# Two gated attention layers with modulation, residual scaling and layer normalization

A Trainium2 kernel in Tile, and a series of changes to it. Each change is traced through the code, then its result is given.

Each projection multiplies operands that were split into a rounded part and a remainder (`hi`, `lo`), accumulating three products per tile in PSUM. `Weights` loads the entries of `srcs` in list order and splits them, apart from those in `VALUES`, into `whi`/`wlo` tiles, which have four slots per tag, while `att_steps` lays out the first attention layer as rows of score, transpose and value pieces. For each pair of heads, `merge` interleaves those rows with projection pieces: it paces by cost, and an attention piece can demand that a minimum number of fill pieces be traced before it. The gate tile `gA[p]` is written by `gev`, multiplied by the attention sums in `pvA_fn` and stored to `ogd`, from which the output projection reads. Reads and writes of a tile are ordered in the order in which the code traces them, so the order that `merge` chooses decides which write a read sees.

## The inputs

The reference program's inputs, by name, type and shape:

~~~text
x: float32 [1, 1024, 1024]
c: float32 [1, 1024]
ctx: float32 [1, 256, 1024]
c_ctx: float32 [1024]
w_ada: float32 [2, 1024, 3072]
b_ada: float32 [2, 3072]
ln_g: float32 [2, 1024]
ln_b: float32 [2, 1024]
a_w_in: float32 [1, 1024, 2560]
a_w_out: float32 [1, 1024, 1024]
a_sink: float32 [1, 16]
b_w_in: float32 [1, 1024, 4096]
b_w_out: float32 [1, 1024, 1024]
b_rel_bias: float32 [1, 16, 15, 31]
~~~

## The kernel

This version passes the check below. Parts that the changes do not touch are left out, as marked.

~~~python
import math
from contextlib import ExitStack, nullcontext
import ml_dtypes
import numpy as np
import concourse.bass as bass
import concourse.tile as tile
from concourse import bacc, mybir
from concourse.bass_utils import run_bass_kernel_spmd
F32 = mybir.dt.float32
F32R = mybir.dt.float32r
BF16 = mybir.dt.bfloat16
AF = mybir.ActivationFunctionType
ALU = mybir.AluOpType
PSUM = bass.MemoryType.PSUM
DRAM = bass.MemoryType.DRAM
P = 128
D = 1024
S = 1024
C = 256
T = S + C
NH = 16
KT = D // P
ALPHA = math.sqrt(2.0)
EPS = 1e-5
NEG = -1e30
SWAP = [(j + 16) % 32 for j in range(32)]
CHUNKS = ((0, 512), (512, 512), (1024, 256))
AHEAD_A, LIFT_A = 3, 80
AHEAD_B, LIFT_B = 3, 40
BARE_B = 108
GATED_LAST = 1 << 20
SEG = (7, 7, 7, 7, 7, 7, 6, 0)
def f32(ap):
    return ap.bitcast(F32)
class Split:
    def __init__(self, hi, lo):
        self.hi, self.lo = hi, lo
class Tokens:
    def __init__(self, pool, name):
        self.t = [
            [pool.tile([P, KT, n], F32R, tag=f"{x}{c}", bufs=1, name=f"{name}{x}{c}") for c, (_, n) in enumerate(CHUNKS)]
            for x in "hl"
        ]
    def at(self, kt, tok):
        c = min(tok.start // 512, 2)
        return [t[c][:, kt, tok.start - c * 512 : tok.stop - c * 512] for t in self.t]
class OutWeights:
    def __init__(self, pool, name):
        self.pool, self.name, self.t = pool, name, {}
    def half(self, nh):
        self.t[nh] = [self.pool.tile([P, KT, 512], F32R, tag=f"{x}{nh}", bufs=1, name=f"{self.name}{x}{nh}") for x in "hl"]
    def at(self, kt, sl):
        nh, c = sl.start // 512, sl.start // 512 * 512
        return [t[:, kt, sl.start - c : sl.stop - c] for t in self.t[nh]]
def build(tc, i, out):
# ... lines 56 to 59 left out
    def pool(name, side="left", **kw):
        st = ExitStack()
        p = st.enter_context(tc.tile_pool(name=name, bufs=1, side=side, reuse_waits="tile", **kw))
        return p, st
    dr = es.enter_context(tc.tile_pool(name="dr", bufs=1, space=DRAM))
    ps = es.enter_context(tc.tile_pool(name="ps", bufs=1, space=PSUM))
    def psbig(name):
        return ps.tile([P, 1024], F32, tag="big", bufs=2, name=name)
    def psone(name):
        return ps.tile([P, 512], F32, tag="one", bufs=4, name=name)
    cp = es.enter_context(tc.tile_pool(name="cp", bufs=1, side="left"))
    cr, cr_st = pool("cr", "right")
    ident = cp.tile([P, P], F32, name="ident")
    cT = cp.tile([P, KT, 2], F32, name="cT")
    nc.scalar.dma_start(cT, i["cT"])
    bad = cp.tile([P, 64], F32, name="bad")[:, 0:52]
    sel = bad[:, 48:52]
    lnc = cp.tile([P, 2, KT], F32, name="lnc")
    half = cr.tile([P, 1], F32, name="half")
    nc.vector.memset(half, -0.5)
    dcol = cp.tile([P, 32, 2], F32, name="dcol")
    colA = cp.tile([P, 2, KT], F32, name="colA")
    colB = cp.tile([P, 2, KT], F32, name="colB")
    kdA = dr.tile([2, 256, T], F32, name="kdA")
    vdA = dr.tile([T, 4, P], F32, name="vdA")
    ogd = dr.tile([8, P, T], F32, name="ogdA")
    ogs = dr.tile([7, 2, P, S], F32, name="ogdB")
    zdd = dr.tile([S, D], F32, name="zdd")
    qdB = [dr.tile([2, P, S], F32, name=f"qdB{p}") for p in range(8)]
    kdB = [dr.tile([2, P, T], F32, name=f"kdB{p}") for p in range(8)]
    vdB = [dr.tile([T, 4, P], F32, name=f"vdB{q}") for q in range(4)]
    wp, wp_st = pool("wp", "left")
    def lift(n):
        return tc.high_priority(n) if n else nullcontext()
    def raw_tile(name):
        return wp.tile([P, 512], F32, tag="wraw", bufs=2, name=name)
    class Weights:
        def __init__(self, srcs):
            self.srcs = srcs
            self.raw, self.got = {}, {}
            self.nl = self.ns = 0
            self.cap = NA
        def load(self, upto):
            while self.nl < min(upto, self.cap):
                j = self.nl
                self.raw[j] = pp.tile([P, 512], F32, tag="wraw", bufs=4, name=f"wr{j}") if j < 8 else raw_tile(f"wr{j}")
                dma(self.raw[j], self.srcs[j])
                self.nl += 1
        def split(self, upto):
            while self.ns < min(upto, self.cap):
# ... lines 110 to 112 left out
                if j in VALUES:
                    t = pp.tile([P, 2, 512], F32R, tag="wada", bufs=10, name=f"wv{j}")
                    hi, lo = t[:, 0], t[:, 1]
                else:
                    hi = wp.tile([P, 512], F32R, tag="whi", bufs=4, name=f"wh{j}")
                    lo = wp.tile([P, 512], F32R, tag="wlo", bufs=4, name=f"wl{j}")
                nc.scalar.copy(hi, r)
                e = nc.vector if 0 < j < 8 or j >= NA and j % 2 else nc.gpsimd
                if j == 1:
                    self.second = lambda lo=lo, r=r, hi=hi: nc.vector.tensor_tensor(lo, r, f32(hi), ALU.subtract)
                else:
                    e.tensor_tensor(lo, r, f32(hi), ALU.subtract)
                self.got[j] = (hi, lo)
                self.ns += 1
    srcs, pos = [], {}
    def add_w(key, aps):
        pos[key] = len(srcs)
        srcs.extend(aps)
    KEYS, VALUES = (0, 1, 4, 5), (2, 3, 6, 7)
    for h in range(2):
        srcs.extend([i["wAk"][nt, h] for nt in range(2)] + [i["wAv"][2 * h + q] for q in range(2)])
    for p in range(8):
        add_w(("Aq", p), [i["wAq"][p, h] for h in range(2)])
        add_w(("Ag", p), [i["wAg"][p, h] for h in range(2)])
    NA = len(srcs)
    for p in range(8):
        add_w(("Bk", p), [i["wBk"][p, h] for h in range(2)])
        add_w(("Bq", p), [i["wBq"][p, h] for h in range(2)])
        if p % 2 == 0:
            add_w(("Bv", p // 2), [i["wBv"][p // 2, q] for q in range(4)])
        add_w(("Bg", p), [i["wBg"][p, h] for h in range(2)])
    w = Weights(srcs)
    def proj_pieces(j0, u, chunks, evac):
        pieces = []
        state = {}
        def piece(ci, t0, n, kq):
            def run():
                if ci == 0 and kq == 0:
                    w.split(j0 + 2)
                    w.split(j0 + 4)
                    w.load(j0 + 6)
                if kq == 0:
                    state["ps"] = psone(f"pj{j0}_{ci}")
                pt = state["ps"]
                for kt in (kq,):
                    hi, lo = w.got[j0 + kt // 4]
                    sl = slice((kt % 4) * P, (kt % 4 + 1) * P)
                    rh, rl = u.at(kt, slice(t0, t0 + n))
                    mm(pt[:, :n], hi[:, sl], rh, start=kt == 0, stop=False)
                    mm(pt[:, :n], hi[:, sl], rl, start=False, stop=False)
                    mm(pt[:, :n], lo[:, sl], rh, start=False, stop=kt == KT - 1)
                if kq == 7:
                    evac(pt, t0, n)
            return (3 * 0.425 * n, run)
        for ci, (t0, n) in enumerate(chunks):
            for kq in range(8):
                pieces.append(piece(ci, t0, n, kq))
        return pieces
    def vproj_pieces(j0, u, evac, b0=0):
        pieces = []
        state = {}
        def piece(b, t, kq):
            def run():
# ... lines 176 to 181 left out
                if t == 0 and kq == 0:
                    state[b] = psone(f"pv{j0}_{b}")
                pt = state[b][:, t * 256 : (t + 1) * 256]
                tok = slice((2 * b + t) * P, (2 * b + t + 1) * P)
                for kt in (2 * kq, 2 * kq + 1):
                    hi, lo = w.got[j0 + kt // 2 if j0 >= 0 else VALUES[kt // 2]]
                    sl = slice((kt % 2) * 256, (kt % 2 + 1) * 256)
                    lh, ll = u.at(kt, tok)
                    mm(pt, lh, hi[:, sl], start=kt == 0 and t == 0, stop=False)
                    mm(pt, lh, lo[:, sl], start=False, stop=False)
# ... lines 192 to 194 left out
            return (6 * 109, run)
        for bs in ((0, 1), (2,), (3,), (4,)) if b0 == 0 and j0 == pos["Bv", 0] else [(b,) for b in range(b0, 5)]:
            for kq in range(4):
                pieces += [piece(b, t, kq) for b in bs for t in range(2)]
        return pieces
    def st_tile(pl):
        return pl.tile([P, 2, 512], F32R, tag="st", bufs=2, name="st")
    def v_evac(pl, vd):
        def evac(pt, b):
            st = st_tile(pl)
            for t in range(2):
                v = st[:, t].rearrange("p (h l d) -> p h l d", h=4, l=2)
                src = pt[:, t * 256 : (t + 1) * 256].rearrange("p (h d) -> p h d", h=4)
                nc.scalar.activation(v[:, :, 0, :], src, AF.Copy, scale=0.5)
                nc.vector.scalar_tensor_tensor(v[:, :, 1, :], src, 0.5, f32(v[:, :, 0, :]), ALU.mult, ALU.subtract)
            t0 = 2 * b * P
            dma(vd[t0 : t0 + 2 * P].rearrange("(t p) h e -> p t (h e)", p=P), f32(st))
        return evac
    def g_evac(pl, g):
        def evac(pt, t0, n):
            th = pl.tile([P, 512], F32, tag="ra", bufs=1, name="th")
            nc.scalar.activation(th[:, :n], pt[:, :n], AF.Tanh, scale=0.5)
            nc.vector.scalar_tensor_tensor(
                g[:, t0 : t0 + n], th[:, :n], 1.0, pt[:, :n], ALU.add, ALU.mult
            )
        return evac
    def merge(att, fill, lead=0.0):
        ta = sum(a[0] for a in att) or 1.0
        tf = sum(f[0] for f in fill)
        ia = jf = 0
        ca = cf = 0.0
        while ia < len(att) or jf < len(fill):
            need = att[ia][2] if ia < len(att) and len(att[ia]) > 2 else 0
            if jf < len(fill) and (ia == len(att) or jf < need or cf - lead <= ca * (tf - lead) / ta):
                cf += fill[jf][0]
                fill[jf][1]()
                jf += 1
            else:
                ca += att[ia][0]
                att[ia][1]()
                ia += 1
    class Sub:
        pass
    def sm_first(pl, sc, width, bias, scale, init, name):
        s = Sub()
        s.w = width
        s.t = pl.tile([P, 656], F32, tag="s", bufs=3, name=f"s_{name}")
        st = pl.tile([P, 16], F32, tag="m", bufs=4, name=f"m_{name}")
        s.m, s.sum, s.rs = (st[:, x : x + 1] for x in range(3))
        outp, in1 = s.t[:, :width], bias
        if len(bias.shape) == 3:
            outp = outp.rearrange("p (a b) -> p a b", a=bias.shape[1])
            sc = sc.rearrange("p (a b) -> p a b", a=bias.shape[1])
        nc.vector.tensor_tensor_reduce(
            outp, sc, in1, scale, init if init is not None else 3e38, ALU.add, ALU.min, accum_out=s.m
        )
        n = width
        if init is not None:
            nc.gpsimd.tensor_copy(s.t[:, width : width + 1], init)
            n += 1
        nc.scalar.activation(s.t[:, :n], s.t[:, :n], AF.Exp, bias=s.m, scale=-1.0, accum_out=s.sum)
        return s
    def sm_second(s):
        nc.vector.reciprocal(s.rs, s.sum)
        nc.gpsimd.tensor_scalar(s.t[:, : s.w], s.t[:, : s.w], s.rs, 1.0, ALU.mult, ALU.mult)
    def sm_transpose(s, order, pt, hl, name):
        n = len(order)
        tp = psbig(f"T_{name}")
        for k, src in enumerate(order):
            nc.tensor.transpose(tp[:, k * P : (k + 1) * P], s.t[:, src * P : (src + 1) * P], ident)
        tv = tp[:, : n * P].rearrange("p (k q) -> p k q", k=n)
# ... lines 266 to 270 left out
    def pt_tile(pl, name):
        return Split(
            pl.tile([P, 5, 2, P], F32R, tag="pth", bufs=2, name=f"pth_{name}"),
            pl.tile([P, 5, 2, P], F32R, tag="ptl", bufs=2, name=f"ptl_{name}"),
        )
    def wo_load(src, j):
        r = f32(wp.tile([P, 512], F32R, tag="whi" if j % 2 else "wlo", bufs=4, name=f"wor{j}"))
        dma(r, src[j % 8][:, HALVES[j // 8]])
        return r
    def wo_split(wo, r, j, engines):
        kt, sl = j % 8, HALVES[j // 8]
        if kt == 0:
            wo.half(j // 8)
        hi, lo = wo.at(kt, sl)
        nc.scalar.copy(hi, r)
        engines[j % len(engines)].tensor_tensor(lo, r, f32(hi), ALU.subtract)
    def wo_piece(wo, src, j):
        wo_split(wo, wo_load(src, j), j, (nc.gpsimd, nc.vector))
    def gate_rows(dst, src):
        pg = psbig("gate")
        for j in range(KT):
            nc.tensor.transpose(pg[:, j * P : (j + 1) * P], src[:, j : j + 1].to_broadcast([P, P]), ident)
        nc.scalar.copy(dst, pg)
    def og_load(b):
        rs = []
        for k0 in range(0, KT, 4):
            r = raw_tile("ogr").rearrange("p (k t) -> p k t", k=4)
            dma(r, ogd[k0 : k0 + 4, :, b * P : (b + 1) * P].rearrange("k p t -> p k t"))
            rs.append(r)
        return rs
    def ogs_load(b, alloc):
        o = []
        for k0 in range(0, KT - 1, 4):
            n = min(4, KT - 1 - k0)
            t = alloc(k0 // 4, n)
            for x in range(2):
                dma(f32(t[x]), ogs[k0 : k0 + n, x, :, b * P : (b + 1) * P].rearrange("k p t -> p k t"))
            o += [(t[0][:, k], t[1][:, k]) for k in range(n)]
        return o
    def og_home(pl, tag, bufs=1):
        t = pl.tile([P, 2, KT - 1, P], F32R, tag=tag, bufs=bufs, name="og")
        return lambda k, n: [t[:, x, 4 * k : 4 * k + n] for x in range(2)]
    def og_spare(k, n):
        return [
            wp.tile([P, 512], F32R, tag=x, bufs=4, name="og")[:, : n * P].rearrange("p (k t) -> p k t", k=n)
            for x in ("whi", "wlo")
        ]
    def og_split(pl, rs, tag):
        t = pl.tile([P, 2, KT, P], F32R, tag=tag, bufs=1, name="og")
        k0 = 0
        for r in rs:
            ks = slice(k0, k0 + r.shape[1])
            nc.scalar.copy(t[:, 0, ks], r)
            nc.vector.tensor_tensor(t[:, 1, ks], r, f32(t[:, 0, ks]), ALU.subtract)
            k0 = ks.stop
        return [(t[:, 0, k], t[:, 1, k]) for k in range(k0)]
    def og_small(rs):
        o = []
        for r in rs:
            n = r.shape[1]
            h, l = (
                wp.tile([P, 512], F32R, tag=x, bufs=4, name="og")[:, : n * P].rearrange("p (k t) -> p k t", k=n)
# ... lines 333 to 338 left out
    HALVES = (slice(0, 512), slice(512, 1024))
    def part_of(y, sl):
        if len(y) == 3 and sl.start == 768:
            return y[2][:, : sl.stop - sl.start]
        nh, c = sl.start // 512, sl.start // 512 * 512
        return y[nh][:, sl.start - c : sl.stop - c]
    def out_part(y, sl, o, w, kts):
        yy = part_of(y, sl)
        for kt in kts:
            h, l = o[kt]
            wh, wl = w.at(kt, sl)
            mm(yy, h, wh, start=kt == 0, stop=False)
            mm(yy, h, wl, start=False, stop=False)
            mm(yy, l, wh, start=False, stop=kt == KT - 1)
    def ln_stats(pl, st):
        mv = pl.tile([P, 2], F32, tag="mv", bufs=2, name="mv")
        rs = pl.tile([P, 2], F32, tag="rsd", bufs=2, name="rsd")
        nc.vector.bn_aggr(mv, st)
        nc.vector.tensor_scalar(rs[:, 0:1], mv[:, 1:2], EPS, None, ALU.add)
        nc.gpsimd.tensor_tensor(rs[:, 1:2], rs[:, 0:1], half, ALU.pow)
        return mv, rs
# ... lines 360 to 363 left out
    th0 = pp.tile([P, KT, 2], F32, name="th0")
    sil = pp.tile([P, KT, 32], F32, name="sil")
    nc.gpsimd.memset(sil, 0.0)
    zero = pp.tile([P, 512], BF16, name="zero")
    nc.vector.memset(zero, 0.0)
    def warm(out, n):
        for _ in range(n):
            mm(out, zero[:, 0:P], zero, start=True, stop=True)
# ... lines 372 to 375 left out
    cos = ap_.tile([P, S], F32, name="cos")
    sin = ap_.tile([P, S], F32, name="sin")
    msk = ap_.tile([P, 1152], BF16, name="msk")
    nsk = ap_.tile([P, NH], F32, name="nsk")
    adc = pp.tile([P, KT, 2, 2], F32, name="adc")
    def rope_evac(store, pl, bufs):
        def evac(pt, t0, n):
            if t0 >= S:
                store(pt[:, :n], t0, n)
                return
            a = pl.tile([P, 512], F32, tag="ra", bufs=bufs, name="ra")
            b = pl.tile([P, 512], F32, tag="rb", bufs=bufs, name="rb")
            nc.vector.stream_shuffle(b, pt, SWAP)
            nc.vector.tensor_tensor(a, pt, cos[:, t0 : t0 + n], ALU.mult)
            nc.gpsimd.tensor_tensor(b, b, sin[:, t0 : t0 + n], ALU.mult)
            nc.vector.tensor_tensor(a, a, b, ALU.add)
            store(a, t0, n)
        return evac
    def k_store(nt):
        def store(src, t0, n):
            st = st_tile(pp)
            nc.scalar.copy(st[:, 0, :n], src)
            nc.vector.tensor_tensor(st[:, 1, :n], src, f32(st[:, 0, :n]), ALU.subtract)
            dma(kdA[:, nt * P : (nt + 1) * P, t0 : t0 + n].rearrange("l p t -> p l t"), f32(st[:, :, :n]))
        return store
# ... lines 401 to 404 left out
    def mod_load(kt, upto):
        wada[kt] = [pp.tile([P, 4, 2 * P], F32, tag="wada", bufs=10, name="wada") for _ in range(2)]
        for hf in range(2):
            dma(wada[kt][hf], i["wadaC"][kt, hf])
        if kt == 0:
            dma(bad, i["bada"])
            nc.vector.tensor_scalar(bad[:, 8:16], bad[:, 8:16], 1.0, None, ALU.add)
        w.load(upto)
        raws[kt] = pp.tile([P, T], F32, tag="hraw", bufs=4, name="hraw")
        dma(raws[kt], i["hT"][:, kt, :])
    def mod_rows(kt):
# ... lines 416 to 428 left out
        rows[kt] = pp.tile([P, P], F32, tag="rows", bufs=2, name="rows")
# ... lines 430 to 443 left out
    def u_make(kt):
        r = raws.pop(kt)
        for c, (t0, n) in enumerate(CHUNKS):
# ... lines 447 to 453 left out
            else:
                nc.vector.tensor_scalar(x, x, sc, sh, ALU.mult, ALU.add)
            if c == 1 and kt == 0:
                tc.keep_in_program_order(w.second())
            hi, lo = uA.at(kt, tok)
            nc.scalar.copy(hi, x)
            nc.vector.tensor_tensor(lo, x, f32(hi), ALU.subtract)
    def k_mm(kt, which=slice(None), fixed=False):
        ps = []
        for c, (t0, n) in enumerate(CHUNKS):
            for nt in range(2):
                hi, lo = w.got[KEYS[2 * (kt // 4) + nt]]
                sl = slice((kt % 4) * P, (kt % 4 + 1) * P)
                rh, rl = uA.at(kt, slice(t0, t0 + n))
                pt = kps[c, nt] if c < 2 else kc[:, nt * C : nt * C + C]
                ps.append((pt, hi[:, sl], rh, dict(start=kt == 0 and (c < 2 or nt == 0), stop=False)))
                ps.append((pt, lo[:, sl], rh, dict(start=False, stop=False)))
                ps.append((pt, hi[:, sl], rl, dict(start=False, stop=kt == KT - 1 and (c < 2 or nt == 1))))
        for p in ps[which]:
            ins = mm(*p[:3], **p[3])
            if fixed:
                tc.keep_in_program_order(ins)
    def v_mm(kt):
        hi, lo = w.got[VALUES[kt // 2]]
        sl = slice((kt % 2) * 256, (kt % 2 + 1) * 256)
        for t in range(4):
            lh, ll = uA.at(kt, slice(t * P, (t + 1) * P))
            pt = vps[:, t * 256 : (t + 1) * 256]
            mm(pt, lh, hi[:, sl], start=kt == 0 and t % 2 == 0, stop=False)
            mm(pt, lh, lo[:, sl], start=False, stop=False)
            mm(pt, ll, hi[:, sl], start=False, stop=kt == KT - 1 and t % 2 == 1)
# ... lines 485 to 515 left out
    dma(nsk, i["sink"])
    nc.vector.tensor_scalar(nsk, nsk, -1.0, None, ALU.mult)
    dma(msk, i["maskA"])
    dhalf = cp.tile([P, 24, 2], F32, name="dhalf")
    gh, sums = [], []
    def dot_sum():
        if sums:
            t, acc = sums.pop()
            tc.keep_in_program_order(nc.scalar.activation(t, t, AF.Copy, scale=0.5, accum_out=acc))
    def dot_half(h, j):
        def run():
            dot_sum()
            if j == 0:
                gh.clear()
                for v in range(2):
                    t = px.tile([P, 512], F32, tag=f"gh{v}", bufs=1, name="gh")
                    dma(t, bass.AP(i["cr"].tensor, v * D + h * 512, [[0, P], [1, 512]]))
                    th = px.tile([P, 512], F32, tag="gw", bufs=2, name="gth")
                    nc.scalar.activation(th, t, AF.Tanh, scale=0.5)
                    nc.vector.scalar_tensor_tensor(t, th, 1.0, t, ALU.add, ALU.mult)
                    gh.append(t)
            acc = dhalf if h else dcol
            t = px.tile([P, 512], F32, tag="gw", bufs=2, name="gw")
            dma(t, i["wadaT"][j, :, h * 512 : (h + 1) * 512])
            o = ap_.tile([P, 512], F32, tag="ra", bufs=1, name="gj")
            nc.vector.tensor_tensor_reduce(o, t, gh[0], 0.5, 0.0, ALU.mult, ALU.add, accum_out=acc[:, j, 0:1])
            nc.gpsimd.tensor_tensor(t, t, gh[1], ALU.mult)
            sums.append((t, acc[:, j, 1:2]))
        return (0.0, run, 0)
    def dots_end():
        dot_sum()
        for v in range(2):
            d = dcol[:, 0:24, v]
            nc.vector.tensor_tensor(d, d, dhalf[:, 0:24, v], ALU.add)
            nc.vector.tensor_tensor(d, d, bad[:, 16:40], ALU.add)
            shift, scale = dcol[:, 8:16, v], dcol[:, 16:24, v]
            nc.vector.scalar_tensor_tensor(colA[:, v, :], scale, 1.0, lnc[:, 0, :], ALU.add, ALU.mult)
            nc.vector.scalar_tensor_tensor(colB[:, v, :], scale, 1.0, lnc[:, 1, :], ALU.add, ALU.mult)
            nc.vector.tensor_tensor(colB[:, v, :], colB[:, v, :], shift, ALU.add)
    dots = [dot_half(h, j) for h in range(2) for j in range(24)]
    evs = []
    for c, (t0, n) in enumerate(CHUNKS):
        for nt in range(2):
            pt = kps[c, nt] if c < 2 else kc[:, nt * C : nt * C + C]
            evs.append((1.0, lambda nt=nt, pt=pt, t0=t0, n=n: rope_evac(k_store(nt), pp, 2)(pt, t0, n)))
    merge(evs, [])
    for b in range(2):
        v_evac(pp, vdA)(vps[:, b * 512 : (b + 1) * 512], b)
    merge([], vproj_pieces(-1, uA, v_evac(pp, vdA), 2))
    pp_st.close()
    pq, pq_st = pool("attA", "right")
    qA, gA, kA, vA = {}, {}, {}, {}
    def q_store(p):
        def store(src, t0, n):
            if t0 == 0:
                for h in range(2):
                    qA[2 * p + h] = pq.tile([P, T], F32R, tag="qA", bufs=4, name=f"qA{2 * p + h}")
            for h in range(2):
                q = qA[2 * p + h]
                a = slice(h * 64, h * 64 + 64)
                b = slice(64 - h * 64, 128 - h * 64)
                nc.scalar.copy(q[a, t0 : t0 + n], src[a])
                nc.vector.tensor_tensor(q[b, t0 : t0 + n], src[a], f32(q[a, t0 : t0 + n]), ALU.subtract)
        return store
    def qprojA(p):
        return proj_pieces(pos["Aq", p], uA, CHUNKS, rope_evac(q_store(p), ap_, 1))
    def gprojA(p):
        def gev(pt, t0, n):
            if t0 == 0:
                gA[p] = pq.tile([P, T], F32, tag="gA", bufs=2, name=f"gA{p}")
            g_evac(ap_, gA[p])(pt, t0, n)
        return proj_pieces(pos["Ag", p], uA, CHUNKS, gev)
    def k_load(kv, l):
        k = pq.tile([P, T], F32R, tag="kA", bufs=3, name=f"kA{kv}_{l}")
        for x in range(2):
            dma(f32(k[x * 64 : x * 64 + 64]), kdA[l, kv * 64 : kv * 64 + 64, :])
        kA[kv, l] = k
    def v_loadA(kv):
        v = pq.tile([P, 10, P], F32R, tag="vA", bufs=2, name=f"vA{kv}")
        dma(f32(v), vdA[:, kv, :].rearrange("(t p) e -> p t e", p=P))
        vA[kv] = v
    subsA = [(p, b, h) for p in range(8) for b in range(10) for h in range(2)]
    stA, ptA, pvA = {}, {}, {}
    def tilesA(b):
        if b >= 8:
            return [8, 9]
        return list(range(max(0, b - 1), min(8, b + 2))) + [8, 9]
    def qkA(k):
        p, b, h = subsA[k]
        q = qA[2 * p + h]
        sc = psbig(f"S_A{k}")
        ql = q[:, b * P : (b + 1) * P]
        n = len(tilesA(b)) * P - 256
        for l in range(2):
            kk = kA[p // 2, l]
# ... lines 611 to 614 left out
        if b == 0:
            m = msk[:, 128:640]
        elif b == 7:
            m = msk[:, 640:1152]
        elif b >= 8:
            m = msk[:, 384:640]
        else:
# ... lines 622 to 625 left out
    def trA(k):
        p, b, h = subsA[k]
        if h == 0:
            ptA[p, b] = pt_tile(px, f"A{k}")
        s = stA.pop(k)
        sm_transpose(s, list(range(s.w // P)), ptA[p, b], h, f"A{k}")
    def pvA_fn(p, b, part):
        if b % 2 == 0 and part == 0:
            pvA[p] = psone(f"pvA{p}_{b}")
        o = pvA[p][:, (b % 2) * 256 : (b % 2) * 256 + 256]
        tl = tilesA(b)
        pt = ptA[p, b]
        for k, t in enumerate(tl):
            x = (pt.lo if part else pt.hi)[:, k].rearrange("p h q -> p (h q)")
            mm(o, vA[p // 2][:, t, :], x, start=k == 0 and not part, stop=part == 1 and k == len(tl) - 1)
        if not part:
            return
        del ptA[p, b]
        if b % 2 == 1:
            tmp = px.tile([P, 2, P], F32, tag="otmp", bufs=1, name="otmp")
            pv = pvA[p].rearrange("p (b h q) -> p b h q", b=2, h=2)
            heads = [(h, slice(h * 64, h * 64 + 64)) for h in range(2)]
            for h, hs in heads:
                nc.scalar.copy(tmp[hs], pv[64:128, :, h, :])
            for h, hs in heads:
                nc.vector.tensor_tensor(tmp[hs], pv[0:64, :, h, :], tmp[hs], ALU.add)
            tok = slice((b - 1) * P, (b + 1) * P)
            g = gA[p][:, tok]
            nc.gpsimd.tensor_tensor(g, tmp.rearrange("p b q -> p (b q)"), g, ALU.mult)
            if p == 7:
                dma(ogd[p][:, tok], g)
            elif b == 9:
                dma(ogd[p], gA[p])
    def att_steps(subs, qk, st, tr, pv, last_of_unit, costs, need, ahead, rise, split=False):
        seq = []
        n = len(subs)
        for k in range(-ahead, n + 2 + split):
            row = []
            def t_piece(k=k):
                if k + 1 < n:
                    with lift(rise(k)):
                        sm_second(st[k + 1])
                if k >= 0:
                    tr(k)
            def s_piece(k=k):
                qk(k + ahead)
            def v_piece(k=k):
                pv(k - 2)
            def v_first(k=k):
                pv(k - 2, 0)
            def v_second(k=k):
                pv(k - 3, 1)
            if -1 <= k < n:
                row.append((costs[0] if k >= 0 else 0.0, t_piece, 0))
            if k + ahead < n:
                row.append((costs[1], s_piece, 0))
            if split and 0 <= k - 2 < n and last_of_unit(k - 2):
                row.append((costs[2] / 2, v_first, 0))
            elif split and k - 3 >= 0 and last_of_unit(k - 3):
                row.append((costs[2] / 2, v_second, need(k - 3, k + ahead)))
            elif not split and k - 2 >= 0 and last_of_unit(k - 2):
                row.append((costs[2], v_piece, need(k - 2, k + ahead)))
            seq.append(row)
        return seq
    G7_AT = (8, 24, 40)
    def needA(k, kq):
        p, b, _ = subsA[k]
        if b % 2 == 0 or p != min(kq // 20, 7):
            return 0
        c = (b >= 4) + (b >= 8)
        return G7_AT[c] if p == 7 else 8 * (c + 1)
    rowsA = att_steps(
        subsA, qkA, stA, trA, lambda k, x: pvA_fn(*subsA[k][:2], x), lambda k: subsA[k][2] == 1,
        (545, 545, 1090), needA, AHEAD_A, lambda k: LIFT_A, True,
    )
    k_load(0, 0)
    k_load(0, 1)
    v_loadA(0)
    merge([], qprojA(0))
    px, px_st = pool("attA2", "right")
    for p in range(8):
        att = [x for row in rowsA[p * 20 : (p + 1) * 20] for x in row]
        if p % 2 == 0 and p:
            k_load(p // 2, 1)
        if p % 2 == 1 and p < 7:
            att.insert(20, (0.0, lambda p=p: k_load(p // 2 + 1, 0), 0))
            att.insert(24, (0.0, lambda p=p: v_loadA(p // 2 + 1), 0))
        if p < 7:
            n = len(att)
            for g in range(SEG[p]):
                att.insert(3 + g * (n // SEG[p] + 1), dots.pop(0))
            if not dots:
                att.append((0.0, dots_end, 0))
            merge(att, gprojA(p) + qprojA(p + 1), lead=0.0)
        else:
            att += [x for row in rowsA[8 * 20 :] for x in row]
            g7, fill = gprojA(7), []
            woA = OutWeights(up, "woA")
            for n, piece in enumerate(g7):
                fill.append(piece)
                if n >= 8:
                    fill.append((200.0, lambda j=n - 8: wo_piece(woA, i["wAo"], j)))
            assert len(fill) == G7_AT[2]
            oA0, yA0, zA0 = [], [], []
            def og_first():
                oA0.extend(og_small(og_load(0)))
                yA0.extend(psone(f"yA0_{nh}") for nh in range(2))
                for sl, x in zip(HALVES, ("whi", "wlo")):
                    zA0.append(f32(wp.tile([P, 512], F32R, tag=x, bufs=4, name="zA0")))
                    dma(zA0[-1], i["htok"][0][:, sl])
            fill.append((0.0, og_first))
            for n in range(2 * KT):
                fill.append((300.0, lambda n=n: out_part(yA0, HALVES[n // KT], oA0, woA, (n % KT,))))
            gts = up.tile([P, 2, D], F32, tag="l2", bufs=1, name="gates")
            att.insert(-8, (0.0, lambda: gate_rows(gts[:, 0], dcol[:, 0:8, 0]), 0))
            merge(att[:-6], fill, lead=1500.0)
            gate_rows(gts[:, 1], dcol[:, 0:8, 1])
            raw = og_load(1)
            merge(att[-6:], [])
    px_st.close()
    pq_st.close()
# ... lines 747 to 749 left out
    oa, oa_st = pool("outA", "right")
    w.cap = len(srcs)
    w.split(NA + 4)
    def u_from(b, zn):
        v = 1 if b >= 8 else 0
        tok = slice(b * P, (b + 1) * P)
        for hf in range(2):
            ks = slice(4 * hf, 4 * hf + 4)
            ut = oa.tile([P, 4, P], F32, tag="ut", bufs=1, name="ut")
# ... lines 759 to 762 left out
            for k in range(4):
                kt = 4 * hf + k
                src, dst = tp[:, k * P : (k + 1) * P], ut[:, k, :]
                if b < 8:
                    src = src.rearrange("p (r j c) -> p j r c", r=2, c=8)
                    dst = dst.rearrange("p (j r c) -> p j r c", r=2, c=8)
                nc.vector.tensor_scalar(dst, src, colA[:, v, kt : kt + 1], colB[:, v, kt : kt + 1], ALU.mult, ALU.add)
            for c in range(2) if b < 8 else (2,):
                if b < 8:
# ... lines 772 to 775 left out
                else:
                    src = ut
                    hi, lo = uB.at(ks, tok)
                nc.scalar.copy(hi, src)
                nc.gpsimd.tensor_tensor(lo, src, f32(hi), ALU.subtract)
    pend = None
    for b in range(10):
        z = oa.tile([P, D], F32, tag="z", bufs=2, name="z")
# ... lines 784 to 798 left out
        for sl, yy, x in zip(HALVES, yh, zA0) if b == 0 else ((slice(0, D), y, z),):
            nc.vector.tensor_tensor(yy, yy, g[:, sl], ALU.mult)
            nc.vector.scalar_tensor_tensor(z[:, sl], x, ALPHA, yy, ALU.mult, ALU.add)
        st = oa.tile([P, 2, 6], F32, tag="stat", bufs=2, name="stat")
        for nh in range(2):
            nc.vector.bn_stats(st[:, nh, :], z[:, HALVES[nh]])
        mv, rs = ln_stats(oa, st)
        nc.vector.scalar_tensor_tensor(rs[:, 0:1], mv[:, 0:1], -1.0, rs[:, 1:2], ALU.mult, ALU.mult)
        nc.scalar.activation(z, z, AF.Identity, bias=rs[:, 0:1], scale=rs[:, 1:2])
        if b < 8:
            dma(zdd[b * P : (b + 1) * P, :], z)
        pend = (b, z)
    def k_evac(dst, pl):
        def evac(pt, t0, n):
            st = st_tile(pl[-1])
            nc.scalar.activation(st[:, 0, :n], pt[:, :n], AF.Copy, scale=0.125)
            nc.vector.scalar_tensor_tensor(st[:, 1, :n], pt[:, :n], 0.125, f32(st[:, 0, :n]), ALU.mult, ALU.subtract)
            dma(dst[:, :, t0 : t0 + n].rearrange("l p t -> p l t"), f32(st[:, :, :n]))
        return evac
    def q_evac(dst, pl):
        def evac(pt, t0, n):
            st = st_tile(pl[-1])
            nc.scalar.copy(st[:, 0, :n], pt[:, :n])
            nc.vector.tensor_tensor(st[:, 1, :n], pt[:, :n], f32(st[:, 0, :n]), ALU.subtract)
            dma(dst[:, :, t0 : t0 + n].rearrange("l p t -> p l t"), f32(st[:, :, :n]))
        return evac
    evp = [oa]
    k0 = proj_pieces(pos["Bk", 0], uB, CHUNKS, k_evac(kdB[0], evp))
    q0 = proj_pieces(pos["Bq", 0], uB, CHUNKS[:2], q_evac(qdB[0], evp))
    for _, f in k0[:16]:
        f()
# ... lines 830 to 836 left out
    mskB = bp.tile([P, 2, 384], BF16, name="mskB")
    dma(mskB, i["maskB"])
    bias = [bp.tile([P, 2, 640], F32, name=f"bias{n}") for n in range(2)]
    for t in bias:
        nc.gpsimd.memset(t[:, :, 384:640], 0.0)
    gB = {}
    def gprojB(p):
        def gev(pt, t0, n):
            if t0 == 0:
                gB[p] = bp.tile([P, S], F32, tag="gB", bufs=2, name=f"gB{p}")
            g_evac(bp, gB[p])(pt, t0, n)
        return proj_pieces(pos["Bg", p], uB, CHUNKS[:2], gev)
    def kqvB(p):
        if p == 0:
            r = q0[8:] + k0[16:]
        else:
            r = proj_pieces(pos["Bk", p], uB, CHUNKS, k_evac(kdB[p], evp))
            r += proj_pieces(pos["Bq", p], uB, CHUNKS[:2], q_evac(qdB[p], evp))
        if p % 2 == 0:
            r += vproj_pieces(pos["Bv", p // 2], uB, v_evac(bp, vdB[p // 2]))
        return r
    qB, kB, vB, eB = {}, {}, {}, {}
    def head_load(h):
        p, a = h // 2, h % 2
        q = bp.tile([P, S], F32R, tag="qB", bufs=2, name=f"qB{h}")
# ... lines 862 to 864 left out
        for l in range(2):
            k = bp.tile([P, T], F32R, tag=f"kB{l}", bufs=2, name=f"kB{h}_{l}")
# ... lines 867 to 869 left out
        v = bp.tile([P, 10, P], F32R, tag="vB", bufs=2, name=f"vB{h}")
        dma(f32(v), vdB[h // 4][:, h % 4, :].rearrange("(t p) e -> p t e", p=P))
        vB[h] = v
    def e_load(h):
        e = bp.tile([P, 16, 31], F32, tag="er", bufs=2, name=f"er{h}")
        dma(e.rearrange("p a b -> p (a b)"), bass.AP(i["rel"].tensor, h * 32 * 31, [[31, 16], [1, 8], [1, 16 * 31]]))
        eB[h] = e
    def rev(a, n):
        return slice(a, a - n if a >= n else None, -1)
# ... lines 879 to 908 left out
    def trB(k):
        h, jp, r = subsB[k]
        if r == 0:
            t = bp.tile([P, 2, 5, 2, P], F32R, tag="pt", bufs=2, name=f"pt_B{k}")
            ptB[h, jp] = Split(t[:, 1], t[:, 0])
            bothB[h, jp] = t
        s = stB.pop(k)
        j = 2 * jp + r
        order = [0, 1, 2, 3] if j == 0 else [2, 3, 0, 1] if j == 7 else [1, 2, 3, 4, 0] if r == 0 else [0, 1, 3, 4, 2]
        sm_transpose(s, order, ptB[h, jp], r, f"B{k}")
    later = []
    def pvB_fn(h, jp):
# ... lines 921 to 939 left out
        tmp = bp.tile([P, 2, P], F32, tag="otmp", bufs=1, name="otmp")
# ... lines 941 to 949 left out
        elif a == 1 and jp % 2:
            toks = [slice((jp - 1) * 256, (jp + 1) * 256)] if p < 6 else [slice(x * 256, x * 256 + 256) for x in (jp - 1, jp)]
            later.extend(lambda tok=tok: gated_parts(p, tok) for tok in toks)
    def gated_parts(p, tok):
        st = st_tile(bp)
        st = st[:, :, 0 : tok.stop - tok.start]
        nc.scalar.copy(st[:, 0], gB[p][:, tok])
        nc.vector.tensor_tensor(st[:, 1], gB[p][:, tok], f32(st[:, 0]), ALU.subtract)
        dma(ogs[p][:, :, tok].rearrange("x p t -> p x t"), f32(st))
    def for_last(tok):
        nc.scalar.copy(o7[:, 0, tok], gB[7][:, tok])
        e = nc.gpsimd if tok.stop < S else nc.vector
        e.tensor_tensor(o7[:, 1, tok], gB[7][:, tok], f32(o7[:, 0, tok]), ALU.subtract)
# ... lines 963 to 965 left out
    def woB_loads(js, homes):
        js = list(js)
        for home in homes:
            t = f32(home())
            for c in range(t.shape[1] // 512):
                j = js.pop(0)
                worB[j] = t[:, c * 512 : c * 512 + 512]
                dma(worB[j], i["wBo"][j % KT][:, HALVES[j // KT]])
    def woB_split(j):
        if j % KT == 0:
            woB.half(j // KT)
        r = worB.pop(j)
        hi, lo = woB.at(j % KT, HALVES[j // KT])
        nc.scalar.copy(hi, r)
        nc.vector.tensor_tensor(lo, r, f32(hi), ALU.subtract)
    def wide_home():
        return bp.tile([P, D], F32, tag="gsil", bufs=1, name="worB")
    def raw_home():
        return raw_tile("worB")
    def small_home(x):
        return lambda: wp.tile([P, 512], F32R, tag=x, bufs=4, name="worB")
    def q_home():
        return bp.tile([P, S], F32R, tag="qB", bufs=2, name="worB")
    def k_home():
        return bp.tile([P, T], F32R, tag="kB0", bufs=2, name="worB")
# ... lines 991 to 1006 left out
    def start_B():
        head_load(0)
# ... lines 1009 to 1011 left out
    gsil = bp.tile([P, D], F32, tag="gsil", bufs=1, name="gsil")
    gwB = {}
    def gate_load(j, x):
        gwB[j, x] = bp.tile([P, 512], F32, tag="gwB", bufs=1, name=f"gwB{j}_{x}")
        if j < 0:
            if x == 0:
                dma(gsil, bass.AP(i["cr"].tensor, 0, [[0, P], [1, D]]))
        else:
            dma(gwB[j, x], i["wadaT"][24 + j][:, HALVES[x]])
    def gate_dot(j, x):
        t = gwB.pop((j, x))
        g, acc = gsil[:, HALVES[x]], dcol[:, 24 + j, 0:1]
        if j < 0:
            nc.scalar.activation(t, g, AF.Tanh, scale=0.5)
            nc.vector.scalar_tensor_tensor(g, t, 1.0, g, ALU.add, ALU.mult)
            return
        nc.vector.tensor_tensor_reduce(t, t, g, 0.5, acc if x else 0.0, ALU.mult, ALU.add, accum_out=acc)
        if j == KT - 1 and x:
            nc.vector.tensor_tensor(dcol[:, 24:32, 0], dcol[:, 24:32, 0], bad[:, 40:48], ALU.add)
# ... lines 1031 to 1052 left out
    def grid_rows(t, b):
        return t.rearrange("(r c) d -> r c d", c=64)[:, 8 * b : 8 * b + 8, :]
    o7 = ub.tile([P, 2, S], F32R, tag="h2", bufs=1, name="o7")
    y0, o0, y1, o1 = [], [], [], []
    def og_first():
        o0.extend(ogs_load(0, og_home(ub, "l2")))
        y0.append(psone("yB0_0"))
    def og_next():
        o1.extend(ogs_load(1, og_spare))
        y1.append(psone("yB1_0"))
    def y_first(y, o, kt, nh):
        out_part(y, HALVES[nh], o, woB, (kt,))
    def need7(x):
        return x if len(x) < 3 else (x[0], x[1], len(fill7) if x[2] == GATED_LAST else 0)
# ... lines 1067 to 1094 left out
    for j in range(4):
        t = ob.tile([P, D], F32, name=f"vec{j}")
# ... lines 1097 to 1101 left out
    for b in range(8):
        x = ob.tile([P, D], F32, tag="x", bufs=3, name="x")
# ... lines 1104 to 1115 left out
        if b == 0:
            g1 = ob.tile([P, D], F32, name="g1")
            gate_rows(g1, dcol[:, 24:32, 0])
        z = ob.tile([P, D], F32, tag="z", bufs=3, name="z")
        st = ob.tile([P, 3, 6], F32, tag="stat", bufs=2, name="stat")
# ... lines 1121 to 1137 left out
def halves(w):
    n = w.shape[1] // P
    return np.ascontiguousarray(w.reshape(2, 4, P, n, P).transpose(3, 0, 2, 1, 4)).reshape(n, 2, P, 512)
def quarters(w):
    n = w.shape[1] // 256
    return np.ascontiguousarray(w.reshape(4, 2, P, n, 256).transpose(3, 0, 2, 1, 4)).reshape(n, 4, P, 512)
# ... lines 1144 to 1170 left out
def kernel(x, c, ctx, c_ctx, w_ada, b_ada, ln_g, ln_b, a_w_in, a_w_out, a_sink, b_w_in, b_w_out, b_rel_bias):
# ... lines 1172 to 1178 left out
    sel = np.kron(np.eye(2, dtype=np.float32), np.tile(np.eye(32, 2, dtype=np.float32), (2, 1)))
# ... lines 1180 to 1210 left out
    ins = {
        k: nc.dram_tensor(f"in_{k}", a.shape, mybir.dt.from_np(a.dtype), kind="ExternalInput").ap() for k, a in arrays.items()
    }
    o = nc.dram_tensor("out_h", (S, D), F32, kind="ExternalOutput").ap()
# ... lines 1215 to 1219 left out
~~~

## The check

Each version is built for the chip and then run in the instruction-level simulator with its race detector on. The run must end, and the outputs must be finite and agree with the reference within bounds. A version can fail by a data race (a PSUM bank conflict among them), a semaphore race, a deadlock, NaN or inf, wrong values, a read of memory that it has not written, or a refusal by the build. The simulator fills memory that was never written with NaN and refuses most reads of bytes that still belong to an earlier tile. Tile gives a tile its slot at its first write; tiles of one tag take their slots in the order in which the code first writes them, while other ready work may be reordered; a deadlock over slots is found when the kernel is built.

## Change 1, to the kernel above

~~~diff
--- before.py
+++ after.py
@@ -131,9 +131,11 @@
     KEYS, VALUES = (0, 1, 4, 5), (2, 3, 6, 7)
     for h in range(2):
         srcs.extend([i["wAk"][nt, h] for nt in range(2)] + [i["wAv"][2 * h + q] for q in range(2)])
-    for p in range(8):
-        add_w(("Aq", p), [i["wAq"][p, h] for h in range(2)])
-        add_w(("Ag", p), [i["wAg"][p, h] for h in range(2)])
+    for p in range(9):
+        if p < 8:
+            add_w(("Aq", p), [i["wAq"][p, h] for h in range(2)])
+        if p:
+            add_w(("Ag", p - 1), [i["wAg"][p - 1, h] for h in range(2)])
     NA = len(srcs)
     for p in range(8):
         add_w(("Bk", p), [i["wBk"][p, h] for h in range(2)])
@@ -225,7 +227,8 @@
         ca = cf = 0.0
         while ia < len(att) or jf < len(fill):
             need = att[ia][2] if ia < len(att) and len(att[ia]) > 2 else 0
-            if jf < len(fill) and (ia == len(att) or jf < need or cf - lead <= ca * (tf - lead) / ta):
+            free = jf < len(fill) and (ia == len(att) or len(fill[jf]) < 3 or fill[jf][2]())
+            if free and (ia == len(att) or jf < need or cf - lead <= ca * (tf - lead) / ta):
                 cf += fill[jf][0]
                 fill[jf][1]()
                 jf += 1
@@ -580,6 +583,19 @@
     def qprojA(p):
         return proj_pieces(pos["Aq", p], uA, CHUNKS, rope_evac(q_store(p), ap_, 1))
     def gprojA(p):
+        def gate(pt, t0, n):
+            th = ap_.tile([P, 512], F32, tag="ra", bufs=1, name="th")
+            nc.scalar.activation(th[:, :n], pt[:, :n], AF.Tanh, scale=0.5)
+            nc.vector.scalar_tensor_tensor(th[:, :n], th[:, :n], 1.0, pt[:, :n], ALU.add, ALU.mult)
+            g = gA[p][:, t0 : t0 + n]
+            nc.gpsimd.tensor_tensor(g, g, th[:, :n], ALU.mult)
+            if t0 >= S:
+                dma(ogd[p], gA[p])
+        if p < 7:
+            pieces = proj_pieces(pos["Ag", p], uA, CHUNKS, gate)
+            for c, b in enumerate((3, 7, 9)):
+                pieces[8 * c + 7] += (lambda b=b: (p, b) in summed,)
+            return pieces
         def gev(pt, t0, n):
             if t0 == 0:
                 gA[p] = pq.tile([P, T], F32, tag="gA", bufs=2, name=f"gA{p}")
@@ -596,6 +612,7 @@
         vA[kv] = v
     subsA = [(p, b, h) for p in range(8) for b in range(10) for h in range(2)]
     stA, ptA, pvA = {}, {}, {}
+    summed = set()
     def tilesA(b):
         if b >= 8:
             return [8, 9]
@@ -647,15 +664,17 @@
             heads = [(h, slice(h * 64, h * 64 + 64)) for h in range(2)]
             for h, hs in heads:
                 nc.scalar.copy(tmp[hs], pv[64:128, :, h, :])
+            tok = slice((b - 1) * P, (b + 1) * P)
+            if p < 7 and b == 1:
+                gA[p] = pq.tile([P, T], F32, tag="gA", bufs=2, name=f"gA{p}")
+            g = gA[p][:, tok]
+            to = tmp if p == 7 else g.rearrange("p (b q) -> p b q", b=2)
             for h, hs in heads:
-                nc.vector.tensor_tensor(tmp[hs], pv[0:64, :, h, :], tmp[hs], ALU.add)
-            tok = slice((b - 1) * P, (b + 1) * P)
-            g = gA[p][:, tok]
-            nc.gpsimd.tensor_tensor(g, tmp.rearrange("p b q -> p (b q)"), g, ALU.mult)
+                nc.vector.tensor_tensor(to[hs], pv[0:64, :, h, :], tmp[hs], ALU.add)
+            summed.add((p, b))
             if p == 7:
+                nc.gpsimd.tensor_tensor(g, tmp.rearrange("p b q -> p (b q)"), g, ALU.mult)
                 dma(ogd[p][:, tok], g)
-            elif b == 9:
-                dma(ogd[p], gA[p])
     def att_steps(subs, qk, st, tr, pv, last_of_unit, costs, need, ahead, rise, split=False):
         seq = []
         n = len(subs)
@@ -687,13 +706,12 @@
                 row.append((costs[2], v_piece, need(k - 2, k + ahead)))
             seq.append(row)
         return seq
-    G7_AT = (8, 24, 40)
+    G7_AT = (16, 32, 48)
     def needA(k, kq):
         p, b, _ = subsA[k]
         if b % 2 == 0 or p != min(kq // 20, 7):
             return 0
-        c = (b >= 4) + (b >= 8)
-        return G7_AT[c] if p == 7 else 8 * (c + 1)
+        return G7_AT[(b >= 4) + (b >= 8)] if p == 7 else 0
     rowsA = att_steps(
         subsA, qkA, stA, trA, lambda k, x: pvA_fn(*subsA[k][:2], x), lambda k: subsA[k][2] == 1,
         (545, 545, 1090), needA, AHEAD_A, lambda k: LIFT_A, True,
@@ -703,6 +721,7 @@
     v_loadA(0)
     merge([], qprojA(0))
     px, px_st = pool("attA2", "right")
+    rest = []
     for p in range(8):
         att = [x for row in rowsA[p * 20 : (p + 1) * 20] for x in row]
         if p % 2 == 0 and p:
@@ -716,10 +735,12 @@
                 att.insert(3 + g * (n // SEG[p] + 1), dots.pop(0))
             if not dots:
                 att.append((0.0, dots_end, 0))
-            merge(att, gprojA(p) + qprojA(p + 1), lead=0.0)
+            g = gprojA(p)
+            merge(att, rest + qprojA(p + 1) + g[:16], lead=0.0)
+            rest = g[16:]
         else:
             att += [x for row in rowsA[8 * 20 :] for x in row]
-            g7, fill = gprojA(7), []
+            g7, fill = gprojA(7), rest
             woA = OutWeights(up, "woA")
             for n, piece in enumerate(g7):
                 fill.append(piece)
~~~

The gate of pairs 0 to 6 now multiplies attention sums already written into `gA[p]`; its last eight pieces move into the next pair's fill, and the weight list is reordered. Two things are to be checked: whether each `gate` chunk is traced after `pvA_fn` has summed every token it reads, and whether `whi`/`wlo` slots come free in the order in which `Weights.split` takes them.

`rowsA` begins at `k = -3`, so pair 0's `att` covers `k` from -3 to 16. `v_second` completes sub `k - 3`: `(0, 3)` enters `summed` at `k = 10` and `(0, 5)` at `k = 14`. `(0, 7)` is sub 15 and needs `k = 18`, a row of pair 1's `att`.

Pair 0's fill is `qprojA(1)` and `g[:16]`, which contains piece 15, the evacuation of columns 512 to 1023. Its condition is false through the whole `att`. Then `ia == len(att)` makes `free` true without asking, and the piece traces `nc.gpsimd.tensor_tensor(g, g, th[:, :n], ALU.mult)`. `pvA_fn` has written columns 0 to 767 of `gA[0]`; columns 768 to 1023 are read before any write to them.

`srcs` now runs Aq0 at 8, Aq1 at 10, Ag0 at 12, Aq2 at 14, which is the fill's order. Each split two entries ahead takes slots of a projection already traced in full, so the slots hold. The gate's read of `gA[0]` meets bytes that this tile has not written.

Verdict: it reads memory that it has not written, or goes out of bounds.

Result: the version read memory that it had not written, or went out of bounds.

~~~text
RuntimeError: Attempt to read data for sbuf tensor gA0_1404 (id: 172) accessed memory that's potentially conflicting with
  - st_968 (line 203, 
~~~

## Change 2, to the kernel above

This one passes the check and is taken as given; a later change starts from it.

~~~diff
--- before.py
+++ after.py
@@ -225,7 +225,8 @@
         ca = cf = 0.0
         while ia < len(att) or jf < len(fill):
             need = att[ia][2] if ia < len(att) and len(att[ia]) > 2 else 0
-            if jf < len(fill) and (ia == len(att) or jf < need or cf - lead <= ca * (tf - lead) / ta):
+            free = jf < len(fill) and (ia == len(att) or len(fill[jf]) < 3 or fill[jf][2]())
+            if free and (ia == len(att) or jf < need or cf - lead <= ca * (tf - lead) / ta):
                 cf += fill[jf][0]
                 fill[jf][1]()
                 jf += 1
@@ -580,6 +581,19 @@
     def qprojA(p):
         return proj_pieces(pos["Aq", p], uA, CHUNKS, rope_evac(q_store(p), ap_, 1))
     def gprojA(p):
+        def gate(pt, t0, n):
+            th = ap_.tile([P, 512], F32, tag="ra", bufs=1, name="th")
+            nc.scalar.activation(th[:, :n], pt[:, :n], AF.Tanh, scale=0.5)
+            nc.vector.scalar_tensor_tensor(th[:, :n], th[:, :n], 1.0, pt[:, :n], ALU.add, ALU.mult)
+            g = gA[p][:, t0 : t0 + n]
+            nc.gpsimd.tensor_tensor(g, g, th[:, :n], ALU.mult)
+            if t0 >= S:
+                dma(ogd[p], gA[p])
+        if p < 7:
+            pieces = proj_pieces(pos["Ag", p], uA, CHUNKS, gate)
+            for c, b in enumerate((3, 7, 9)):
+                pieces[8 * c + 7] += (lambda b=b: (p, b) in summed,)
+            return pieces
         def gev(pt, t0, n):
             if t0 == 0:
                 gA[p] = pq.tile([P, T], F32, tag="gA", bufs=2, name=f"gA{p}")
@@ -596,6 +610,7 @@
         vA[kv] = v
     subsA = [(p, b, h) for p in range(8) for b in range(10) for h in range(2)]
     stA, ptA, pvA = {}, {}, {}
+    summed = set()
     def tilesA(b):
         if b >= 8:
             return [8, 9]
@@ -647,15 +662,17 @@
             heads = [(h, slice(h * 64, h * 64 + 64)) for h in range(2)]
             for h, hs in heads:
                 nc.scalar.copy(tmp[hs], pv[64:128, :, h, :])
+            tok = slice((b - 1) * P, (b + 1) * P)
+            if p < 7 and b == 1:
+                gA[p] = pq.tile([P, T], F32, tag="gA", bufs=2, name=f"gA{p}")
+            g = gA[p][:, tok]
+            to = tmp if p == 7 else g.rearrange("p (b q) -> p b q", b=2)
             for h, hs in heads:
-                nc.vector.tensor_tensor(tmp[hs], pv[0:64, :, h, :], tmp[hs], ALU.add)
-            tok = slice((b - 1) * P, (b + 1) * P)
-            g = gA[p][:, tok]
-            nc.gpsimd.tensor_tensor(g, tmp.rearrange("p b q -> p (b q)"), g, ALU.mult)
+                nc.vector.tensor_tensor(to[hs], pv[0:64, :, h, :], tmp[hs], ALU.add)
+            summed.add((p, b))
             if p == 7:
+                nc.gpsimd.tensor_tensor(g, tmp.rearrange("p b q -> p (b q)"), g, ALU.mult)
                 dma(ogd[p][:, tok], g)
-            elif b == 9:
-                dma(ogd[p], gA[p])
     def att_steps(subs, qk, st, tr, pv, last_of_unit, costs, need, ahead, rise, split=False):
         seq = []
         n = len(subs)
@@ -687,13 +704,12 @@
                 row.append((costs[2], v_piece, need(k - 2, k + ahead)))
             seq.append(row)
         return seq
-    G7_AT = (8, 24, 40)
+    G7_AT = (20, 36, 52)
     def needA(k, kq):
         p, b, _ = subsA[k]
         if b % 2 == 0 or p != min(kq // 20, 7):
             return 0
-        c = (b >= 4) + (b >= 8)
-        return G7_AT[c] if p == 7 else 8 * (c + 1)
+        return G7_AT[(b >= 4) + (b >= 8)] if p == 7 else 0
     rowsA = att_steps(
         subsA, qkA, stA, trA, lambda k, x: pvA_fn(*subsA[k][:2], x), lambda k: subsA[k][2] == 1,
         (545, 545, 1090), needA, AHEAD_A, lambda k: LIFT_A, True,
@@ -703,6 +719,7 @@
     v_loadA(0)
     merge([], qprojA(0))
     px, px_st = pool("attA2", "right")
+    rest = []
     for p in range(8):
         att = [x for row in rowsA[p * 20 : (p + 1) * 20] for x in row]
         if p % 2 == 0 and p:
@@ -716,10 +733,12 @@
                 att.insert(3 + g * (n // SEG[p] + 1), dots.pop(0))
             if not dots:
                 att.append((0.0, dots_end, 0))
-            merge(att, gprojA(p) + qprojA(p + 1), lead=0.0)
+            g = gprojA(p)
+            merge(att, rest + qprojA(p + 1) + g[:12], lead=0.0)
+            rest = g[12:]
         else:
             att += [x for row in rowsA[8 * 20 :] for x in row]
-            g7, fill = gprojA(7), []
+            g7, fill = gprojA(7), rest
             woA = OutWeights(up, "woA")
             for n, piece in enumerate(g7):
                 fill.append(piece)
~~~

## Change 3, to the kernel above

~~~diff
--- before.py
+++ after.py
@@ -131,9 +131,11 @@
     KEYS, VALUES = (0, 1, 4, 5), (2, 3, 6, 7)
     for h in range(2):
         srcs.extend([i["wAk"][nt, h] for nt in range(2)] + [i["wAv"][2 * h + q] for q in range(2)])
-    for p in range(8):
-        add_w(("Aq", p), [i["wAq"][p, h] for h in range(2)])
-        add_w(("Ag", p), [i["wAg"][p, h] for h in range(2)])
+    for p in range(9):
+        if p < 8:
+            add_w(("Aq", p), [i["wAq"][p, h] for h in range(2)])
+        if p:
+            add_w(("Ag", p - 1), [i["wAg"][p - 1, h] for h in range(2)])
     NA = len(srcs)
     for p in range(8):
         add_w(("Bk", p), [i["wBk"][p, h] for h in range(2)])
@@ -225,7 +227,8 @@
         ca = cf = 0.0
         while ia < len(att) or jf < len(fill):
             need = att[ia][2] if ia < len(att) and len(att[ia]) > 2 else 0
-            if jf < len(fill) and (ia == len(att) or jf < need or cf - lead <= ca * (tf - lead) / ta):
+            free = jf < len(fill) and (ia == len(att) or len(fill[jf]) < 3 or fill[jf][2]())
+            if free and (ia == len(att) or jf < need or cf - lead <= ca * (tf - lead) / ta):
                 cf += fill[jf][0]
                 fill[jf][1]()
                 jf += 1
@@ -692,8 +695,7 @@
         p, b, _ = subsA[k]
         if b % 2 == 0 or p != min(kq // 20, 7):
             return 0
-        c = (b >= 4) + (b >= 8)
-        return G7_AT[c] if p == 7 else 8 * (c + 1)
+        return G7_AT[(b >= 4) + (b >= 8)] if p == 7 else 0
     rowsA = att_steps(
         subsA, qkA, stA, trA, lambda k, x: pvA_fn(*subsA[k][:2], x), lambda k: subsA[k][2] == 1,
         (545, 545, 1090), needA, AHEAD_A, lambda k: LIFT_A, True,
~~~

The weight list puts each pair's `Aq` before the previous pair's `Ag`, `merge` accepts an optional condition on fill pieces, and `needA` returns 0 for pairs below 7. Two things are to be checked: whether pacing alone traces each `gA[p]` chunk before `pvA_fn` multiplies by it, and whether `whi`/`wlo` slots can be released while the fill still runs `gprojA(p)` before `qprojA(p + 1)`.

A piece of a 512-column chunk costs `3 * 0.425 * n` = 652.8, and a pair's fill costs 26,112 in all. Attention has 51 costed entries of 545 in pair 0 and 60 in pairs 1 to 6. Pacing therefore runs piece 7, which evacuates chunk 0, after 9 entries in pair 0 and 11 in the others. Block 1's `v_second`, the first user, has 20 and 29 entries before it. Piece 15 runs after 20 and 23 entries; block 5's `v_second` has 44 and 53. Blocks 7 and 9 come in the next pair's `att`, after `merge` has drained `gprojA(p)`. Pair 7 keeps its `G7_AT` counts, so each chunk precedes its use.

Aq1 now lies at 10, Ag0 at 12, Aq2 at 14. `qprojA(0)` leaves entries 8 to 11 in the four slots. Ag0's first piece splits up to 16: 12 and 13 take Aq0's slots, and 14 and 15 wait for Ag0 or Aq1. Their matmuls read only entries 10 to 13, and Aq2 is traced in the next pair, so the slots come free.

Verdict: it passes the check.

Result: the version passed the check.

## Change 4, on top of change 2

This one passes the check and is taken as given; a later change starts from it.

~~~diff
--- before.py
+++ after.py
@@ -131,9 +131,11 @@
     KEYS, VALUES = (0, 1, 4, 5), (2, 3, 6, 7)
     for h in range(2):
         srcs.extend([i["wAk"][nt, h] for nt in range(2)] + [i["wAv"][2 * h + q] for q in range(2)])
-    for p in range(8):
-        add_w(("Aq", p), [i["wAq"][p, h] for h in range(2)])
-        add_w(("Ag", p), [i["wAg"][p, h] for h in range(2)])
+    for p in range(9):
+        if p < 8:
+            add_w(("Aq", p), [i["wAq"][p, h] for h in range(2)])
+        if p:
+            add_w(("Ag", p - 1), [i["wAg"][p - 1, h] for h in range(2)])
     NA = len(srcs)
     for p in range(8):
         add_w(("Bk", p), [i["wBk"][p, h] for h in range(2)])
@@ -709,7 +711,8 @@
         p, b, _ = subsA[k]
         if b % 2 == 0 or p != min(kq // 20, 7):
             return 0
-        return G7_AT[(b >= 4) + (b >= 8)] if p == 7 else 0
+        c = (b >= 4) + (b >= 8)
+        return G7_AT[c] if p == 7 else 8 * (c + 1)
     rowsA = att_steps(
         subsA, qkA, stA, trA, lambda k, x: pvA_fn(*subsA[k][:2], x), lambda k: subsA[k][2] == 1,
         (545, 545, 1090), needA, AHEAD_A, lambda k: LIFT_A, True,
~~~

## Change 5, on top of change 4

~~~diff
--- before.py
+++ after.py
@@ -227,8 +227,7 @@
         ca = cf = 0.0
         while ia < len(att) or jf < len(fill):
             need = att[ia][2] if ia < len(att) and len(att[ia]) > 2 else 0
-            free = jf < len(fill) and (ia == len(att) or len(fill[jf]) < 3 or fill[jf][2]())
-            if free and (ia == len(att) or jf < need or cf - lead <= ca * (tf - lead) / ta):
+            if jf < len(fill) and (ia == len(att) or jf < need or cf - lead <= ca * (tf - lead) / ta):
                 cf += fill[jf][0]
                 fill[jf][1]()
                 jf += 1
@@ -711,8 +710,7 @@
         p, b, _ = subsA[k]
         if b % 2 == 0 or p != min(kq // 20, 7):
             return 0
-        c = (b >= 4) + (b >= 8)
-        return G7_AT[c] if p == 7 else 8 * (c + 1)
+        return G7_AT[(b >= 4) + (b >= 8)] if p == 7 else 0
     rowsA = att_steps(
         subsA, qkA, stA, trA, lambda k, x: pvA_fn(*subsA[k][:2], x), lambda k: subsA[k][2] == 1,
         (545, 545, 1090), needA, AHEAD_A, lambda k: LIFT_A, True,
~~~

`merge` loses the `free` test, so the third field of fill pieces is ignored, and `needA` returns 0 for pairs below 7. Two things are to be checked: whether cost pacing alone traces each `gate` chunk after `pvA_fn` has written all its columns of `gA[p]`, and whether the tiles that attention reads are written in time without a minimum fill count.

Pair 1's fill is `g[12:]` of pair 0, `qprojA(2)` and `g[:12]` of pair 1, costing 26,112; its `att` has 60 entries of 545, or 32,700. One attention entry thus buys 435.2 of fill. Entry 3 of the fill is piece 15 of pair 0, the gate of columns 512 to 1023. Three pieces of 652.8 stand before it, 1,958.4, so it runs after 5 attention entries.

Row 0 (`k = 17`) holds three costed entries, and row 1 holds `t_piece`, `s_piece` and then the `v_second` that sums blocks 6 and 7 of pair 0. That is entry 6. The gate multiply is traced one entry earlier and reads columns 768 to 1023 of `gA[0]` with no write to them. The gate of columns 1024 to 1279 is early too, after 12 entries against an 18th, but its turn comes later.

`qprojA(p)` is drained by the previous `merge`, and for pairs below 7 `pvA_fn` makes `gA[p]` itself, so attention's own inputs hold. The read of unwritten columns of `gA[0]` remains.

Verdict: it reads memory that it has not written, or goes out of bounds.

Result: the version read memory that it had not written, or went out of bounds.

~~~text
RuntimeError: Attempt to read data for sbuf tensor gA0_1398 (id: 172) accessed memory that's potentially conflicting with
  - st_968 (line 203, 
~~~

## Change 6, on top of change 3

~~~diff
--- before.py
+++ after.py
@@ -227,8 +227,7 @@
         ca = cf = 0.0
         while ia < len(att) or jf < len(fill):
             need = att[ia][2] if ia < len(att) and len(att[ia]) > 2 else 0
-            free = jf < len(fill) and (ia == len(att) or len(fill[jf]) < 3 or fill[jf][2]())
-            if free and (ia == len(att) or jf < need or cf - lead <= ca * (tf - lead) / ta):
+            if jf < len(fill) and (ia == len(att) or jf < need or cf - lead <= ca * (tf - lead) / ta):
                 cf += fill[jf][0]
                 fill[jf][1]()
                 jf += 1
@@ -695,7 +694,8 @@
         p, b, _ = subsA[k]
         if b % 2 == 0 or p != min(kq // 20, 7):
             return 0
-        return G7_AT[(b >= 4) + (b >= 8)] if p == 7 else 0
+        c = (b >= 4) + (b >= 8)
+        return G7_AT[c] if p == 7 else 8 * (c + 1)
     rowsA = att_steps(
         subsA, qkA, stA, trA, lambda k, x: pvA_fn(*subsA[k][:2], x), lambda k: subsA[k][2] == 1,
         (545, 545, 1090), needA, AHEAD_A, lambda k: LIFT_A, True,
~~~

`merge` loses the `free` test and `needA` again returns `8 * (c + 1)` for pairs below 7, while the reordered weight list stays. Two things are to be checked: whether `Weights.load` and `Weights.split` can obtain `wraw`, `whi` and `wlo` slots when the list order differs from the fill order, and whether each `gA[p]` chunk is traced before `pvA_fn` multiplies by it.

The list is Aq0 8, Aq1 10, Ag0 12, Aq2 14, Ag1 16; the fill runs Ag0 before Aq1. After `qprojA(0)`, entries 8 to 11 hold the four `whi` and `wlo` slots and entries 12 and 13 the two `wraw` slots. `w.split(NA + 4)` directly after `w.cap = len(srcs)` shows that `split` fetches an entry not yet loaded.

Ag0's first piece splits up to 16. Entries 12 and 13 take Aq0's slots and free `wraw` for 14 and 15. Splitting 14 and 15 waits for Ag0 or Aq1, whose matmuls read only entries 10 to 13. Raw entries 16 and 17 wait for that split, and Ag1 uses them one pair later, after Aq1. No holder waits on a later entry.

For pairs below 7 the fill's first 24 pieces are `gprojA(p)`; pieces 7 and 15 evacuate chunks 0 and 1. `needA` demands 8 before blocks 1 and 3 and 16 before block 5. Blocks 7 and 9 lie in the next `att`, after the fill is drained. Pair 7 keeps its `G7_AT` counts. Each chunk of `gA[p]` precedes its multiply.

Verdict: it passes the check.

Result: the version passed the check.
